# A change to a kernel

A Trainium2 kernel in Tile for eight cores. Each change is traced through the code before it is run; then its result is given, and at the end why.

## The inputs

From the reference program:

~~~python
D_MODEL = 2048
BATCH = 1
SEQ = 256
DEPTH = 2
N_EVEN = (DEPTH + 1) // 2
N_ODD = DEPTH // 2
D_FF = 256 * ((8 * D_MODEL + 3 * 256 - 1) // (3 * 256))
A_WIDTH = D_MODEL
A_CHUNK = 128
A_GROUP = 128
A_HEADS = A_WIDTH // A_GROUP
B_HEAD_DIM = 64
B_WIDTH = D_MODEL
B_HEADS = B_WIDTH // B_HEAD_DIM
B_GROUPS = 4
B_HPG = B_HEADS // B_GROUPS
B_STATE = 128
B_CONV = 4
B_CHUNK = 128
B_CONV_CH = B_WIDTH + 2 * B_GROUPS * B_STATE
AB_IN = 2 * A_WIDTH + B_WIDTH + B_CONV_CH + B_HEADS
AB_MIX = A_WIDTH + B_WIDTH
ATT_HEAD_DIM = 128
N_ATT_HEADS = D_MODEL // ATT_HEAD_DIM
D_HEADS = N_ATT_HEADS // 4
C_HEADS = N_ATT_HEADS - D_HEADS
C_WIDTH = C_HEADS * ATT_HEAD_DIM
D_WIDTH = D_HEADS * ATT_HEAD_DIM
CD_IN = 3 * (C_WIDTH + D_WIDTH)
CD_MIX = C_WIDTH + D_WIDTH
C_QBLOCK = 128
MOBA_BLOCK = 256
MOBA_TOPK = 3
MOBA_QSUB = 32
kernel_name = "hybrid_gmlp_ssd_stickbreak_moba_block"
~~~

The reference program's inputs, by name, type and shape, before any split over the cores:

~~~text
x: bfloat16 [1, 256, 2048]
c: bfloat16 [1, 2048]
norm_mix_g: bfloat16 [2, 2048]
norm_ffn_g: bfloat16 [2, 2048]
ada_w: bfloat16 [2, 2048, 12288]
ada_b: bfloat16 [2, 12288]
ffn_w_gate: bfloat16 [2, 2048, 5632]
ffn_w_up: bfloat16 [2, 2048, 5632]
ffn_w_down: bfloat16 [2, 5632, 2048]
ab_w_in: bfloat16 [1, 2048, 9248]
ab_w_out: bfloat16 [1, 4096, 2048]
gm_ln_g: bfloat16 [1, 2048]
gm_ln_b: bfloat16 [1, 2048]
gm_w_s: bfloat16 [1, 16, 128, 128]
gm_b_s: bfloat16 [1, 16, 128]
ssd_conv_w: bfloat16 [1, 4, 3072]
ssd_conv_b: bfloat16 [1, 3072]
ssd_dt_bias: bfloat16 [1, 32]
ssd_a_log: bfloat16 [1, 32]
ssd_d: bfloat16 [1, 32]
ssd_norm_g: bfloat16 [1, 2048]
cd_w_in: bfloat16 [1, 2048, 6144]
cd_w_out: bfloat16 [1, 2048, 2048]
moba_q_norm_g: bfloat16 [1, 128]
moba_k_norm_g: bfloat16 [1, 128]
~~~

## The kernel

This version passes the check below. Parts that the changes do not touch are left out, as marked.

~~~python
import numpy as np
import concourse.bass as bass
from concourse import mybir
BF = mybir.dt.bfloat16
F32 = mybir.dt.float32
ALU = mybir.AluOpType
AF = mybir.ActivationFunctionType
AX = mybir.AxisListType
G8 = [list(range(8))]
AXES = ("core_a", "core_b", "hbm")
D = 2048
EPS = 1e-6
NEG_BIG = -1e30
NAD = 4
SCALE = 128 ** -0.5
def input_shard_spec():
    return {
        "ffn_w_gate": (None, None, AXES),
        "ffn_w_up": (None, None, AXES),
        "ffn_w_down": (None, AXES, None),
        "cd_w_out": (None, AXES, None),
        "gm_w_s": (None, AXES, None, None),
# ... lines 23 to 33 left out
def kernel(tc, ins, outs):
# ... lines 35 to 37 left out
    es = ExitStack()
    with es:
# ... lines 40 to 44 left out
        def C(name, shape, dt=F32):
            return cst.tile(shape, dt, name=name)
        ALIAS = {"M": "w_t", "xtok": "wtt", "xc": "qk", "yo": "qksq", "lm": "sg",
                 "nsq": "sq", "vsq": "sq", "ysq": "sq", "yat": "ya", "xb": "yb", "fin": "vn"}
        ONE = {"sg", "e_t", "spt", "cbm", "w_t", "wtt", "qksq", "xw"}
        def W(name, shape, dt=F32):
            tag = ALIAS.get(name, name)
            return wk.tile(shape, dt, name=name, tag=tag, bufs=1 if tag in ONE else 2)
        def MM(name):
            return pmm.tile([128, 512], F32, name=name, tag="mm")
        def SM(name, shape=(128, 512), dt=F32):
            return psm.tile(list(shape), dt, name=name, tag="sm")
        pid = sp.partition_id()
        sp256 = sp.snap(pid * 256)
        sp128g = sp.snap((pid // 2) * 128)
        isd = pid // 6
        cdq = sp.snap(pid * 256 + isd * 3072)
        cdk = sp.snap(pid * 256 + isd * 2048)
        cdv = sp.snap(pid * 256 + isd * 1024)
        sp4 = sp.snap(pid * 4)
        last = []
        small = []
        def wdma(out, in_):
            i = sp.dma_start(out=out, in_=in_)
            if len(last) >= 3:
                tc.add_manual_dep(i.ins, last[-3].ins.name,
                                  mybir.DependencyInfo(mybir.DependencyClass.Sync, mybir.DependencyReason.DATA),
                                  reason="pace")
            last.append(i)
            for _ in range(2):
                if small:
                    small.pop(0)()
            return i
        def wa(name):
            return wp.tile([128, 2048], BF, name=name, tag="wa", bufs=14)
        def wd(name):
            return wp.tile([128, 2048], BF, name=name, tag="wd", bufs=NAD)
        def kview(w2d):
            return w2d.rearrange("(k p) n -> p k n", p=128)
# ... lines 84 to 91 left out
        def later(out, in_):
            small.append(lambda: sp.dma_start(out=out, in_=in_))
        V2 = C("V2", [12, 256], BF)
# ... lines 95 to 103 left out
        h4 = C("h4", [128, 12], BF)
# ... lines 105 to 119 left out
        SEL = C("SEL", [128, 8])
# ... lines 121 to 123 left out
        id_f = C("id_f", [128, 128])
# ... lines 125 to 129 left out
        tri2 = C("tri2", [128, 128])
        pool_e.affine_select(out=tri2[:], in_=ones_f[:], pattern=[[-1, 128]], compare_op=ALU.is_ge,
                             fill=0.0, base=0, channel_multiplier=1)
        id_b = C("id_b", [128, 128], BF)
# ... lines 134 to 140 left out
        L = {}
        def kview(w2d):
            return w2d.rearrange("(k p) n -> p k n", p=128)
        def load256(src, off, name, alloc):
            t = []
            for q in range(2):
                w = alloc(name)
                wdma(w[:].rearrange("p (k n) -> p k n", k=8), src[:, 8 * q:8 * q + 8, bass.ds(off, 256)])
                t.append(w)
            return t
        def ada_load(l, c):
            L["ada", l, c] = load256(kview(ins["ada_w"][l]), sp256 + c * 2048, "ada", wd)
        def gu_load(l):
            t = []
            gv = kview(ins["ffn_w_gate"][l])
            uv = kview(ins["ffn_w_up"][l])
            for q in range(8):
                w = wp.tile([128, 2, 1408], BF, name="wg", tag="wg", bufs=8)
                wdma(w[:, :, 0:704], gv[:, 2 * q:2 * q + 2, :])
                wdma(w[:, :, 704:1408], uv[:, 2 * q:2 * q + 2, :])
                t.append(w)
            L["gu", l] = t
        def down_load(l):
            t = []
            for i in range(6):
                w = wa("wdn")
                if i == 0:
                    wdma(w[64:128, :], ins["ffn_w_down"][l][0:64, :])
                else:
                    wdma(w[:], ins["ffn_w_down"][l][128 * i - 64:128 * i + 64, :])
                t.append(w)
            L["down", l] = t
        ada_load(0, 1)
        ada_load(0, 0)
        abw = kview(ins["ab_w_in"][0])
        L["v"] = load256(abw, sp256 + 2048, "abw", wa)
        L["xs"] = load256(abw, sp256 + 6144, "abw", wa)
        t = []
        for q in range(2):
            w = wa("abw")
            v = w[:].rearrange("p (k s n) -> p k s n", k=8, s=2)
            for s_ in range(2):
                wdma(v[:, :, s_, :], abw[:, 8 * q:8 * q + 8, bass.ds(sp128g + 8192 + 512 * s_, 128)])
            t.append(w)
        L["bc"] = t
        wdt = C("wdt", [128, 16, 4], BF)
        wdma(wdt[:], abw[:, :, bass.ds(sp4 + 9216, 4)])
        L["u"] = load256(abw, sp256, "abw", wa)
        L["z"] = load256(abw, sp256 + 4096, "abw", wa)
        L["about"] = []
        for kt in range(4):
            w = wa("abo")
            off = (2048 if kt >= 2 else 0) + 128 * (kt % 2)
            wdma(w[:], ins["ab_w_out"][0][bass.ds(sp256 + off, 128), :])
            L["about"].append(w)
        while small:
            small.pop(0)()
        for c in (2, 4, 3):
            ada_load(0, c)
        gu_load(0)
        down_load(0)
        ada_load(0, 5)
        for c in (1, 0, 2, 4, 3, 5):
            ada_load(1, c)
        cdw = kview(ins["cd_w_in"][0])
        L["k"] = load256(cdw, cdk + 1536, "cdw", wa)
        L["q"] = load256(cdw, cdq, "cdw", wa)
        L["vv"] = load256(cdw, cdv + 3072, "cdw", wa)
        L["cdout"] = []
        for i in range(2):
            w = wa("cdo")
            wdma(w[:], ins["cd_w_out"][0][128 * i:128 * i + 128, :])
            L["cdout"].append(w)
        gu_load(1)
        down_load(1)
        ugf, ug, rd, lnx, ybx = [], [], [], [], []
        for h in range(2):
            ugf.append(C(f"ug{h}", [128, 8, 130]))
            ug.append(ugf[h][:].bitcast(BF))
            rd.append(C(f"rd{h}", [128, 8, 256], BF))
            lnx.append(C(f"lnx{h}", [128, 8, 2]))
            ybx.append(C(f"ybx{h}", [128, 8, 1]))
        cc = es.enter_context(tc.collective(replica_groups=G8, sems=22,
                                            shared_outs=[t_[:] for t_ in ugf + rd + lnx + ybx]))
        es.enter_context(tc.manual_schedule(engines={mybir.EngineType.PE, mybir.EngineType.Pool}))
        sem_i = [0]
        def send(dst, src, **kw):
            s_ = cc.sems[sem_i[0]]
            sem_i[0] += 1
            inc = cc.remote_dma_broadcast_einops(dst, src, remote_sem=s_, **kw)
            cc.wait_inc(s_, inc, acquire=[dst])
        def weave(dense, *sides):
            sides = list(sides)
            for _ in dense:
                for g in list(sides):
                    if next(g, "end") == "end":
                        sides.remove(g)
        def drain(*gens):
            gens = list(gens)
            while gens:
                for g in list(gens):
                    if next(g, "end") == "end":
                        gens.remove(g)
        def seq(*gens):
            for g in gens:
                yield from g
        pc = SM("pc", [128, 512], BF)
        pe.transpose(pc[:, 0:16], cT[:], id_b[0:16, 0:16])
        cact = C("cact", [128, 16], BF)
        act.activation(out=cact[:], in_=pc[:, 0:16], func=AF.Silu)
        vec1 = C("vec1", [128, 2, 16])
        pv = SM("pv", [128, 512], BF)
        for j in range(2):
            pe.transpose(pv[:, 16 * j:16 * j + 16], V1[:, 128 * j:128 * j + 128], id_b[0:16, 0:16])
        dve.tensor_copy(out=vec1[:], in_=pv[:, 0:32].rearrange("p (j n) -> p j n", j=2))
        xo = C("xo", [128, 2, 256])
        for h in range(2):
            px = SM("px", [128, 512], BF)
            for j in range(2):
                pe.transpose(px[:, 128 * j:128 * j + 128], xt[:, h, 128 * j:128 * j + 128], id_b[:])
# ... lines 261 to 264 left out
        gate1 = C("gate1", [128, 2, 2, 2])
        def ada_mm(l, c):
            t = L["ada", l, c]
            ps = SM("pada")
            for j in range(2):
                for k in range(16):
                    pe.matmul(ps[:, j:j + 1], t[k // 8][:, (k % 8) * 256 + 128 * j:(k % 8) * 256 + 128 * j + 128],
                              cact[:, k:k + 1], start=(k == 0), stop=(k == 15))
                yield
            dve.tensor_tensor(out=mods[:, l, c, :].unsqueeze(2), in0=ps[:, 0:2].unsqueeze(2),
                              in1=vec1[:, :, 6 * l + c:6 * l + c + 1], op=ALU.add)
            w = 1 if c >= 3 else 0
            if c % 3 == 1:
                row = 12 + 2 * w + l
                dve.scalar_tensor_tensor(out=gsc[:, l, w, :].unsqueeze(2), in0=mods[:, l, c, :].unsqueeze(2), scalar=1.0,
                                         in1=vec1[:, :, row:row + 1], op0=ALU.add, op1=ALU.mult)
            elif c % 3 == 2:
                dve.tensor_scalar(out=gate1[:, l, w, :], in0=mods[:, l, c, :], scalar1=1.0, scalar2=None, op0=ALU.add)
        def norm_send(l, w, h):
            ts = slice(128 * h, 128 * h + 128)
            payf = W("pay", [128, 130])
            pay = payf[:].bitcast(BF)
            sq = W("nsq", [128, 2, 128], BF)
            dve.tensor_scalar(out=pay[:, 0:128], in0=xo[:, 0, ts], scalar1=gsc[:, l, w, 0:1], scalar2=None, op0=ALU.mult)
            act.activation(out=sq[:], in_=xo[:, :, ts], func=AF.Square)
            act.mul(out=pay[:, 129:257], in_=xo[:, 1, ts], mul=gsc[:, l, w, 1:2])
            for j in range(2):
                dve.tensor_copy(out=pay[:, 129 * j + 128:129 * j + 129], in_=mods[:, l, 3 * w, j:j + 1])
            yield
            ps = SM("pns")
            for j in range(2):
                pe.matmul(ps[:, 0:1], sq[:, j, :], onec[:, 0:1], start=(j == 0), stop=(j == 1))
            dve.tensor_copy(out=payf[:, 129:130], in_=ps[:, 0:1])
            send(ugf[h][:], payf[:], repeat="R p f -> S p R f")
        drain(ada_mm(0, 1))
        drain(ada_mm(0, 0))
        for h in range(2):
            drain(norm_send(0, 0, h))
        vec2 = C("vec2", [128, 2, 12])
        pv2 = SM("pv2", [128, 512], BF)
        for j in range(2):
            pe.transpose(pv2[:, 16 * j:16 * j + 12], V2[:, 128 * j:128 * j + 128], id_b[0:12, 0:12])
        dve.tensor_copy(out=vec2[:], in_=pv2[:, 0:32].rearrange("p (j n) -> p j n", j=2)[:, :, 0:12])
        cdiag = C("cdiag", [128, 4, 4, 128], BF)
        for t in range(4):
            for k in range(4):
                col = vec2[:, t, 1 + k:2 + k] if t < 2 else vec2[:, t - 2, 6 + k:7 + k]
                dve.tensor_scalar(out=cdiag[:, t, k, :], in0=id_b[:], scalar1=col, scalar2=None, op0=ALU.mult)
        def convb(t):
            return vec2[:, t, 5:6] if t < 2 else vec2[:, t - 2, 10:11]
        h4f = C("h4f", [128, 12])
        dve.tensor_copy(out=h4f[:], in_=h4[:])
        an = C("an", [128, 4])
        act.activation(out=an[:], in_=h4f[:, 4:8], func=AF.Exp)
        dve.tensor_scalar(out=an[:], in0=an[:], scalar1=-1.0, scalar2=None, op0=ALU.mult)
        dskip = C("dskip", [128, 4, 128], BF)
        for hd in range(4):
            dve.tensor_scalar(out=dskip[:, hd, :], in0=id_b[:], scalar1=h4f[:, 8 + hd:9 + hd], scalar2=None, op0=ALU.mult)
        wT = C("wT", [128, 2, 128], BF)
        def spatial():
            pw = SM("pw", [128, 512], BF)
            for j in range(2):
                pe.transpose(pw[:, 128 * j:128 * j + 128], gws[:, j, :], id_b[:])
            for j in range(2):
                dve.tensor_tensor(out=wT[:, j, :], in0=pw[:, 128 * j:128 * j + 128], in1=tri_f[:], op=ALU.mult)
            yield
        NEGF = C("NEGF", [128, 256])
        dve.memset(NEGF[:, 0:128], 0.0)
        dve.scalar_tensor_tensor(out=NEGF[:, 128:256], in0=id_f[:], scalar=SEL[:, 1:2], in1=tri2[:],
                                 op0=ALU.mult, op1=ALU.subtract)
        dve.tensor_scalar(out=NEGF[:, 128:256], in0=NEGF[:, 128:256], scalar1=1.0, scalar2=NEG_BIG,
                          op0=ALU.add, op1=ALU.mult)
        gqk = C("gqk", [128, 1])
        dve.tensor_tensor(out=gqk[:], in0=vec2[:, 0, 11:12], in1=vec2[:, 1, 11:12], op=ALU.mult)
        dve.tensor_scalar(out=gqk[:], in0=gqk[:], scalar1=SEL[:, 0:1], scalar2=SEL[:, 1:2], op0=ALU.mult, op1=ALU.add)
        def rsq_col(src_ap, n, scale, eps, name):
            t = W(name + "t", [128, n])
            dve.tensor_scalar(out=t[:], in0=src_ap, scalar1=scale, scalar2=eps, op0=ALU.mult, op1=ALU.add)
            r = W(name + "r", [128, n])
            pool_e.tensor_tensor(out=r[:], in0=t[:], in1=mhalf[:, 0:n], op=ALU.pow)
            return r
        def bc_diag(col):
            dg = W("dg", [128, 128])
            dve.tensor_scalar(out=dg[:], in0=id_f[:], scalar1=col, scalar2=None, op0=ALU.mult)
            return dg
        def bc_mm(dg):
            ps = SM("pbc")
            pe.matmul(ps[:, 0:128], ones_f[:], dg[:], start=True, stop=True)
            return ps
        def rs_begin(h):
            ss = W("nss", [128, 1])
            dve.tensor_reduce(out=ss[:], in_=ugf[h][:, :, 129:130].rearrange("p r o -> p (r o)"), axis=AX.X, op=ALU.add)
            r = rsq_col(ss[:], 1, 1.0 / D, EPS, "nr")
            return r, bc_diag(r[:])
        def rs_end(dg):
            ps = bc_mm(dg)
            bc = W("nbc", [128, 128])
            act.copy(out=bc[:], in_=ps[:, 0:128])
            return bc
        def mv(h, k, n=129):
            return ug[h][:, k // 2, 129 * (k % 2):129 * (k % 2) + n]
        def scaled(ps, n, bc):
            pv_ = ps[:, 0:129 * n].rearrange("p (n f) -> p n f", n=n)
            t = W("ev", [128, 3, 128])
            dve.tensor_tensor(out=t[:, 0:n, :], in0=pv_[:, :, 0:128], in1=bc[:].unsqueeze(1).broadcast_to([128, n, 128]),
                              op=ALU.mult)
            sh = W("evs", [128, 3])
            act.copy(out=sh[:, 0:n].unsqueeze(2), in_=pv_[:, :, 128:129])
            return t, sh
        def fin2(ps, bc, out, func=AF.Identity):
            t, sh = scaled(ps, 2, bc)
            for j in range(2):
                act.activation(out=out[:, j, :], in_=t[:, j, :], func=func, bias=sh[:, j:j + 1])
        def proj2(h, wt, name, out):
            ps = MM(name)
            for j in range(2):
                for k in range(16):
                    c0 = (k % 8) * 256 + 128 * j
                    pe.matmul(ps[:, 129 * j:129 * j + 129], wt[k // 8][:, c0:c0 + 128], mv(h, k),
                              start=(k == 0), stop=(k == 15))
                yield
            out.append(ps)
        def out_proj(h, kts, split):
            src = W("a2as", [128, 16, 128], BF)
            banks = [MM("po") for _ in range(4)]
            def mm(g, m, i):
                wt, mvv = kts[i]
                p0 = 64 if mvv.shape[0] == 64 else 0
                c0 = (4 * g + m) * 128
                pe.matmul(banks[g][:, 128 * m:128 * m + 128], wt[p0:128, c0:c0 + 128], mvv,
                          start=(i == 0 and (m == 0 or split == 0)), stop=(i == len(kts) - 1 and (m == 3 or split == 0)))
            for g in range(4):
                for m in range(4):
                    for i in range(split):
                        mm(g, m, i)
                if split:
                    yield
            for g in range(4):
                for m in range(4):
                    for i in range(split, len(kts)):
                        mm(g, m, i)
                o = src[:, 4 * g:4 * g + 4, :].rearrange("p a t -> p (a t)")
                if g % 2 == 0:
                    act.copy(out=o, in_=banks[g][:])
                else:
                    dve.tensor_copy(out=o, in_=banks[g][:])
                yield
            send(rd[h][:].rearrange("p r (j t) -> p r j t", j=2), src[:].rearrange("p (s j) t -> p s j t", j=2),
                 rearrange="R p S j t -> S p R j t")
        def resid(l, w, h):
# ... lines 415 to 421 left out
            yield
        def chain(l, w, h, delay):
            for _ in range(delay):
                yield
            yield from resid(l, w, h)
            yield from norm_send(l + w, 1 - w, h)
        S = [dict(), dict()]
        xraw = C("xraw", [128, 4, 259], BF)
        dve.memset(xraw[:, :, 0:3], 0.0)
        dtb2 = C("dtb2", [128, 4])
        def need(d, *keys):
            while not all(k in d for k in keys):
                yield
        def ab_v(h):
            s = S[h]
            s["r"], dg = rs_begin(h)
            o = []
            yield from proj2(h, L["v"], "pv1", o)
            s["bc"] = rs_end(dg)
            vT = W("vT", [128, 2, 128], BF)
            fin2(o[0], s["bc"], vT, AF.Gelu_apprx_tanh)
            vsq = W("vsq", [128, 2, 128], BF)
            act.activation(out=vsq[:], in_=vT[:], func=AF.Square)
            s["vT"], s["vsq"] = vT, vsq
        def ab_xs(h):
            o = []
            yield from proj2(h, L["xs"], "pxs", o)
            fin2(o[0], S[h]["bc"], xraw[:, 0:2, 3 + 128 * h:131 + 128 * h])
        def ab_bc(h):
            o = []
            yield from proj2(h, L["bc"], "pbc", o)
            fin2(o[0], S[h]["bc"], xraw[:, 2:4, 3 + 128 * h:131 + 128 * h])
        def ab_dt(h):
            s = S[h]
            pd = SM("pdt")
            if h == 0:
                for k in range(16):
                    pe.matmul(pd[:, 4:8], mv(0, k)[:, 128:129].broadcast_to([128, 128]), wdt[:, k, :],
                              start=(k == 0), stop=(k == 15))
                dve.tensor_tensor(out=dtb2[:], in0=pd[:, 4:8], in1=h4f[:, 0:4], op=ALU.add)
            for k in range(16):
                pe.matmul(pd[:, 0:4], mv(h, k, 128), wdt[:, k, :], start=(k == 0), stop=(k == 15))
            dtr = W("dtr", [128, 4])
            dve.scalar_tensor_tensor(out=dtr[:], in0=pd[:, 0:4], scalar=s["r"][:], in1=dtb2[:], op0=ALU.mult, op1=ALU.add)
            s["dtr"] = dtr
            yield
        def ab_u(h):
            o = []
            yield from proj2(h, L["u"], "pu", o)
            gu = W("guT", [128, 2, 128], BF)
            fin2(o[0], S[h]["bc"], gu, AF.Gelu_apprx_tanh)
            S[h]["gu"] = gu
        def ab_z(h):
            o = []
            yield from proj2(h, L["z"], "pz", o)
            sz = W("szT", [128, 2, 128], BF)
            fin2(o[0], S[h]["bc"], sz, AF.Silu)
            S[h]["sz"] = sz
        Ssb = C("Ssb", [128, 256], BF)
        def ssd(h):
            s = S[h]
            yield from need(s, "dtr")
            xc = W("xc", [128, 4, 128], BF)
            pcv = SM("pcv")
            for t in range(4):
                for k in range(4):
                    pe.matmul(pcv[:, 128 * t:128 * t + 128], cdiag[:, t, k, :], xraw[:, t, 128 * h + k:128 * h + k + 128],
                              start=(k == 0), stop=(k == 3))
            for t in range(4):
                act.activation(out=xc[:, t, :], in_=pcv[:, 128 * t:128 * t + 128], func=AF.Silu, bias=convb(t))
            BT, CT = xc[:, 2, :], xc[:, 3, :]
            dtr = s["dtr"]
            ab_ = W("dab", [128, 4])
            dve.scalar_tensor_tensor(out=ab_[:], in0=dtr[:], scalar=-1.0, in1=dtr[:], op0=ALU.mult, op1=ALU.min)
            act.activation(out=ab_[:], in_=ab_[:], func=AF.Exp)
            act.activation(out=ab_[:], in_=ab_[:], func=AF.Ln, bias=1.0)
            dt = W("dt", [128, 4])
            dve.scalar_tensor_tensor(out=dt[:], in0=dtr[:], scalar=0.0, in1=ab_[:], op0=ALU.max, op1=ALU.add)
            adt = W("adt", [128, 4])
            dve.tensor_tensor(out=adt[:], in0=dt[:], in1=an[:], op=ALU.mult)
            yield
            yield
            pa = SM("pa")
            pe.matmul(pa[:, 0:4], tri_f[:], adt[:], start=True, stop=True)
            acum = W("acum", [128, 4])
            dve.tensor_copy(out=acum[:], in_=pa[:, 0:4])
            pab = SM("pab")
            for hd in range(4):
                pe.matmul(pab[:, 128 * hd:128 * hd + 128], adt[:, hd:hd + 1].broadcast_to([128, 128]), tri_f[:],
                          start=True, stop=True)
            sg = W("sg", [128, 4, 128])
# ... lines 513 to 535 left out
            M = W("M", [128, 4, 128], BF)
# ... lines 537 to 539 left out
            if h == 0:
                xw = W("xw", [128, 4, 64], BF)
                dve.tensor_tensor(out=xw[:], in0=xtok[:, 0:256].rearrange("p (h c) -> p h c", h=4),
                                  in1=wst[:].unsqueeze(2).broadcast_to([128, 4, 64]), op=ALU.mult)
            yield
            yield
            py = SM("py")
            if h == 1:
                pyo = SM("pyo")
                pe.matmul(pyo[:, 0:256], CT, Ssb[:], start=True, stop=True)
                yo = W("yo", [128, 4, 64])
                dve.tensor_tensor(out=yo[:], in0=pyo[:, 0:256].rearrange("p (h c) -> p h c", h=4),
                                  in1=eac[:].unsqueeze(2).broadcast_to([128, 4, 64]), op=ALU.mult)
            for hd in range(4):
                cs = slice(64 * hd, 64 * hd + 64)
                pe.matmul(py[:, cs], M[:, hd, :], xtok[:, cs], start=True, stop=False)
                pe.matmul(py[:, cs], dskip[:, hd, :], xtok[:, cs], start=False, stop=True)
            ytok = W("ytok", [128, 256], BF)
            if h == 0:
                dve.tensor_copy(out=ytok[:], in_=py[:, 0:256])
                pst = SM("pst")
                pe.matmul(pst[:, 0:256], xtok[:, 256:384], xw[:].rearrange("p h c -> p (h c)"), start=True, stop=True)
                act.copy(out=Ssb[:], in_=pst[:, 0:256])
            else:
                dve.tensor_tensor(out=ytok[:], in0=py[:, 0:256], in1=yo[:].rearrange("p h c -> p (h c)"), op=ALU.add)
            yield
            yield from need(s, "sz")
            pyt = SM("pyt", [128, 512], BF)
            for j in range(2):
                pe.transpose(pyt[:, 128 * j:128 * j + 128], ytok[:, 128 * j:128 * j + 128], id_b[:])
            yz = W("yz", [128, 2, 128], BF)
            dve.tensor_tensor(out=yz[:], in0=pyt[:, 0:256].rearrange("p (j t) -> p j t", j=2), in1=s["sz"][:], op=ALU.mult)
            ysq = W("ysq", [128, 2, 128], BF)
            act.activation(out=ysq[:], in_=yz[:], func=AF.Square)
            yield
            pys = SM("pys")
            for j in range(2):
                pe.matmul(pys[:, 0:1], ysq[:, j, :], onec[:, 0:1], start=(j == 0), stop=(j == 1))
# ... lines 578 to 617 left out
            dve.tensor_tensor(out=ya[:], in0=pm[:, 0:256].rearrange("p (j t) -> p j t", j=2), in1=s["gu"][:], op=ALU.mult)
            s["ya"] = ya
        def yb_fin(h):
            s = S[h]
            yield from need(s, "yz")
            yield
            ss = W("yss", [128, 1])
            dve.tensor_reduce(out=ss[:], in_=ybx[h][:].rearrange("p r o -> p (r o)"), axis=AX.X, op=ALU.add)
            r = rsq_col(ss[:], 1, 1.0 / D, EPS, "yr")
            dg = bc_diag(r[:])
            yield
            ps = bc_mm(dg)
            yb = W("yb", [128, 2, 128], BF)
            for j in range(2):
                dve.scalar_tensor_tensor(out=yb[:, j, :], in0=s["yz"][:, j, :], scalar=vec2[:, j, 0:1], in1=ps[:, 0:128],
                                         op0=ALU.mult, op1=ALU.mult)
            s["yb"] = yb
        def ab_out(h):
            s = S[h]
            kts = [(L["about"][j], s["ya"][:, j, :]) for j in range(2)]
            kts += [(L["about"][2 + j], s["yb"][:, j, :]) for j in range(2)]
            yield from out_proj(h, kts, 2)
        acts = [None, None]
        def ffn_up(l, h):
            r, dg = rs_begin(h)
            bc = None
            sg = W("sgt", [128, 6, 128], BF)
            a = W("act", [128, 6, 128], BF)
            for tiles in ((0, 1, 2), (5, 6, 7), (3, 4), (8, 9, 10)):
                n = len(tiles)
                ps = MM("pgu")
                for i in range(n):
                    c0 = tiles[i] * 128
                    for k in range(16):
                        pe.matmul(ps[:, 129 * i:129 * i + 129], L["gu", l][k // 2][:, k % 2, c0:c0 + 128], mv(h, k),
                                  start=(k == 0), stop=(k == 15))
                    if i < n - 1:
                        yield
                if bc is None:
                    bc = rs_end(dg)
                t, sh = scaled(ps, n, bc)
                for i, c in enumerate(tiles):
                    if c <= 5:
                        act.activation(out=sg[64:128, c, :], in_=t[0:64, i, :], func=AF.Silu, bias=sh[0:64, i:i + 1])
                    if c <= 4:
                        act.activation(out=sg[0:64, c + 1, :], in_=t[64:128, i, :], func=AF.Silu, bias=sh[64:128, i:i + 1])
                    if c >= 5:
                        p0 = 64 if c == 5 else 0
                        dve.scalar_tensor_tensor(out=a[p0:128, c - 5, :], in0=t[p0:128, i, :], scalar=sh[p0:128, i:i + 1],
                                                 in1=sg[p0:128, c - 5, :], op0=ALU.add, op1=ALU.mult)
                yield
            acts[h] = a
        def ffn_down(l, h):
            kts = [(L["down", l][i], acts[h][64 if i == 0 else 0:128, i, :]) for i in range(6)]
            yield from out_proj(h, kts, 3)
        kall = C("kall", [128, 2, 256], BF)
        vtok = [C(f"vtok{h}", [128, 2, 128], BF) for h in range(2)]
        A = [dict(), dict()]
        def cd_proj(h):
            s = A[h]
            ts = slice(128 * h, 128 * h + 128)
            r, dg = rs_begin(h)
            o = []
            yield from proj2(h, L["k"], "pk", o)
            bc = rs_end(dg)
            qk = W("qk", [128, 4, 128], BF)
            fin2(o[0], bc, qk[:, 2:4, :])
            yield from proj2(h, L["q"], "pq", o)
            fin2(o[1], bc, qk[:, 0:2, :])
            sq = W("qksq", [128, 4, 128], BF)
            act.activation(out=sq[:], in_=qk[:], func=AF.Square)
            s["sq"], s["qk"] = sq, qk
            yield from proj2(h, L["vv"], "pvv", o)
            vr = W("vraw", [128, 2, 128], BF)
            fin2(o[2], bc, vr)
            s["vr"] = vr
        def attn(h):
# ... lines 695 to 715 left out
            K = 128 * (h + 1)
# ... lines 717 to 736 left out
            P = e
# ... lines 738 to 777 left out
        def cd_out(h):
            yield from out_proj(h, [(L["cdout"][i], A[h]["y"][:, i, :]) for i in range(2)], 0)
        def final(h, delay):
            for _ in range(delay):
                yield
            yield from resid(1, 1, h)
            xb = W("xb", [128, 2, 128], BF)
            dve.tensor_copy(out=xb[:], in_=xo[:, :, 128 * h:128 * h + 128])
            yield
            pf = SM("pfin", [128, 512], BF)
            for j in range(2):
                pe.transpose(pf[:, 128 * j:128 * j + 128], xb[:, j, :], id_b[:])
            fin = W("fin", [128, 128])
            act.copy(out=fin[:].bitcast(BF), in_=pf[:, 0:256])
            send(ugf[h][:, :, 0:128], fin[:], repeat="R p f -> S p R f")
            sp.dma_start(out=outs[0][0][128 * h:128 * h + 128, :].rearrange("p (r f) -> p r f", r=8),
                         in_=ug[h][:, :, 0:256])
        s0, s1, g0, g1 = ssd(0), ssd(1), gmlp(0), gmlp(1)
        y0, y1 = yb_fin(0), yb_fin(1)
        weave(seq(ab_v(0), ab_v(1), ab_xs(0), ab_bc(0), ab_dt(0), ab_xs(1), ab_bc(1), ab_dt(1), spatial(), ab_u(0), ab_z(0),
                  ab_u(1), ab_z(1)), g0, g1, s0, s1, y0, y1)
        drain(s0, g0, y0)
        weave(ab_out(0), s1, g1, y1)
        drain(ada_mm(0, 2), s1, g1, y1)
        drain(ab_out(1))
        drain(ada_mm(0, 4))
        drain(ada_mm(0, 3))
        drain(chain(0, 0, 0, 0))
        def ffn_stage(l, fill, n0, n1):
            weave(ffn_up(l, 0), chain(l, 0, 1, 1))
            weave(ffn_down(l, 0))
            weave(ffn_up(l, 1), n0, fill)
            drain(n0)
            weave(ffn_down(l, 1), fill)
            drain(fill)
        fill = seq(ada_mm(0, 5), *[ada_mm(1, c) for c in (1, 0, 2, 4, 3, 5)])
        ffn_stage(0, fill, chain(0, 1, 0, 6), None)
        a0, a1 = attn(0), attn(1)
        c1 = chain(0, 1, 1, 0)
        weave(cd_proj(0), a0)
        drain(c1)
        weave(cd_proj(1), a0, a1)
        drain(a0)
        weave(cd_out(0), a1)
        drain(a1)
        drain(cd_out(1))
        drain(chain(1, 0, 0, 0))
        ffn_stage(1, iter(()), final(0, 7), None)
        drain(final(1, 0))
~~~

## The check

Each version is built for the chip and then run in the instruction-level simulator with its race detector on. The run must end, and the outputs must be finite and agree with the reference within bounds. A version can fail by a data race, a semaphore race, a deadlock, NaN or inf, wrong values, a read of memory that it has not written, or a refusal by the build. The simulator fills memory that was never written with NaN and refuses most reads of bytes that still belong to an earlier tile. Tile gives a tile its slot at its first write; tiles of one tag take their slots in the order in which the code first writes them, while other ready work may be reordered; a deadlock over slots is found when the kernel is built. The race detector takes semaphore waits and drains, with what follows from them, as order. Queue order serves between TensorE's matmuls and transposes, except in the row-tile case below; on another engine it does not order a compute instruction's write after an earlier compute instruction's read, whatever the distance. It also counts as data races, when nothing orders them, two engines on one PSUM bank and 32-partition quadrant, reads included; two matmuls from different row tiles of one tiling mode into one bank and quadrant; and two Pool instructions in which different Q7 cores both read or both write the same 16 partitions, the cores being counted from each operand's start partition. A wait on an engine's compute instruction covers its earlier compute instructions. Most reads of SBUF or PSUM bytes last written under another tensor's name are refused, padding included.

## Change 1, to the kernel above

~~~diff
--- before.py
+++ after.py
@@ -64,14 +64,18 @@
         sp4 = sp.snap(pid * 4)
         last = []
         small = []
-        def wdma(out, in_):
+        def wdma(out, in_, cost=0.8):
             i = sp.dma_start(out=out, in_=in_)
-            if len(last) >= 3:
-                tc.add_manual_dep(i.ins, last[-3].ins.name,
-                                  mybir.DependencyInfo(mybir.DependencyClass.Sync, mybir.DependencyReason.DATA),
-                                  reason="pace")
-            last.append(i)
-            for _ in range(2):
+            tot = 0.0
+            for j in range(len(last) - 1, -1, -1):
+                tot += last[j][1]
+                if tot >= 2.9:
+                    tc.add_manual_dep(i.ins, last[j][0].ins.name,
+                                      mybir.DependencyInfo(mybir.DependencyClass.Sync, mybir.DependencyReason.DATA),
+                                      reason="pace")
+                    break
+            last.append((i, cost))
+            for _ in range(1):
                 if small:
                     small.pop(0)()
             return i
@@ -145,7 +149,9 @@
             t = []
             for q in range(2):
                 w = alloc(name)
-                wdma(w[:].rearrange("p (k n) -> p k n", k=8), src[:, 8 * q:8 * q + 8, bass.ds(off, 256)])
+                v = w[:].rearrange("p (k n) -> p k n", k=8)
+                for e in range(2):
+                    wdma(v[:, 4 * e:4 * e + 4, :], src[:, 8 * q + 4 * e:8 * q + 4 * e + 4, bass.ds(off, 256)])
                 t.append(w)
             return t
         def ada_load(l, c):
@@ -156,8 +162,8 @@
             uv = kview(ins["ffn_w_up"][l])
             for q in range(8):
                 w = wp.tile([128, 2, 1408], BF, name="wg", tag="wg", bufs=8)
-                wdma(w[:, :, 0:704], gv[:, 2 * q:2 * q + 2, :])
-                wdma(w[:, :, 704:1408], uv[:, 2 * q:2 * q + 2, :])
+                wdma(w[:, :, 0:704], gv[:, 2 * q:2 * q + 2, :], 1.1)
+                wdma(w[:, :, 704:1408], uv[:, 2 * q:2 * q + 2, :], 1.1)
                 t.append(w)
             L["gu", l] = t
         def down_load(l):
@@ -167,7 +173,7 @@
                 if i == 0:
                     wdma(w[64:128, :], ins["ffn_w_down"][l][0:64, :])
                 else:
-                    wdma(w[:], ins["ffn_w_down"][l][128 * i - 64:128 * i + 64, :])
+                    wdma(w[:], ins["ffn_w_down"][l][128 * i - 64:128 * i + 64, :], 1.6)
                 t.append(w)
             L["down", l] = t
         ada_load(0, 1)
@@ -180,7 +186,7 @@
             w = wa("abw")
             v = w[:].rearrange("p (k s n) -> p k s n", k=8, s=2)
             for s_ in range(2):
-                wdma(v[:, :, s_, :], abw[:, 8 * q:8 * q + 8, bass.ds(sp128g + 8192 + 512 * s_, 128)])
+                wdma(v[:, :, s_, :], abw[:, 8 * q:8 * q + 8, bass.ds(sp128g + 8192 + 512 * s_, 128)], 1.5)
             t.append(w)
         L["bc"] = t
         wdt = C("wdt", [128, 16, 4], BF)
@@ -191,7 +197,7 @@
         for kt in range(4):
             w = wa("abo")
             off = (2048 if kt >= 2 else 0) + 128 * (kt % 2)
-            wdma(w[:], ins["ab_w_out"][0][bass.ds(sp256 + off, 128), :])
+            wdma(w[:], ins["ab_w_out"][0][bass.ds(sp256 + off, 128), :], 1.6)
             L["about"].append(w)
         while small:
             small.pop(0)()
@@ -200,7 +206,7 @@
         gu_load(0)
         down_load(0)
         ada_load(0, 5)
-        for c in (1, 0, 2, 4, 3, 5):
+        for c in (1, 0):
             ada_load(1, c)
         cdw = kview(ins["cd_w_in"][0])
         L["k"] = load256(cdw, cdk + 1536, "cdw", wa)
@@ -209,10 +215,13 @@
         L["cdout"] = []
         for i in range(2):
             w = wa("cdo")
-            wdma(w[:], ins["cd_w_out"][0][128 * i:128 * i + 128, :])
+            wdma(w[:], ins["cd_w_out"][0][128 * i:128 * i + 128, :], 1.6)
             L["cdout"].append(w)
+        for c in (2, 4, 3):
+            ada_load(1, c)
         gu_load(1)
         down_load(1)
+        ada_load(1, 5)
         ugf, ug, rd, lnx, ybx = [], [], [], [], []
         for h in range(2):
             ugf.append(C(f"ug{h}", [128, 8, 130]))
@@ -222,7 +231,8 @@
             ybx.append(C(f"ybx{h}", [128, 8, 1]))
         cc = es.enter_context(tc.collective(replica_groups=G8, sems=22,
                                             shared_outs=[t_[:] for t_ in ugf + rd + lnx + ybx]))
-        es.enter_context(tc.manual_schedule(engines={mybir.EngineType.PE, mybir.EngineType.Pool}))
+        es.enter_context(tc.manual_schedule(engines={mybir.EngineType.PE, mybir.EngineType.Pool, mybir.EngineType.DVE,
+                                                   mybir.EngineType.Activation}))
         sem_i = [0]
         def send(dst, src, **kw):
             s_ = cc.sems[sem_i[0]]
@@ -247,7 +257,12 @@
         pc = SM("pc", [128, 512], BF)
         pe.transpose(pc[:, 0:16], cT[:], id_b[0:16, 0:16])
         cact = C("cact", [128, 16], BF)
-        act.activation(out=cact[:], in_=pc[:, 0:16], func=AF.Silu)
+        cth = C("cth", [128, 16])
+        chf = C("chf", [128, 16])
+        act.preload_act_table_set("gelu_apprx_tanh_and_others")
+        act.activation(out=cth[:], in_=pc[:, 0:16], func=AF.Tanh, scale=0.5)
+        dve.tensor_scalar(out=chf[:], in0=pc[:, 0:16], scalar1=0.5, scalar2=None, op0=ALU.mult)
+        dve.scalar_tensor_tensor(out=cact[:], in0=cth[:], scalar=1.0, in1=chf[:], op0=ALU.add, op1=ALU.mult)
         vec1 = C("vec1", [128, 2, 16])
         pv = SM("pv", [128, 512], BF)
         for j in range(2):
@@ -301,27 +316,30 @@
         for h in range(2):
             drain(norm_send(0, 0, h))
         vec2 = C("vec2", [128, 2, 12])
-        pv2 = SM("pv2", [128, 512], BF)
-        for j in range(2):
-            pe.transpose(pv2[:, 16 * j:16 * j + 12], V2[:, 128 * j:128 * j + 128], id_b[0:12, 0:12])
-        dve.tensor_copy(out=vec2[:], in_=pv2[:, 0:32].rearrange("p (j n) -> p j n", j=2)[:, :, 0:12])
         cdiag = C("cdiag", [128, 4, 4, 128], BF)
-        for t in range(4):
-            for k in range(4):
-                col = vec2[:, t, 1 + k:2 + k] if t < 2 else vec2[:, t - 2, 6 + k:7 + k]
-                dve.tensor_scalar(out=cdiag[:, t, k, :], in0=id_b[:], scalar1=col, scalar2=None, op0=ALU.mult)
+        h4f = C("h4f", [128, 12])
+        an = C("an", [128, 4])
+        dskip = C("dskip", [128, 4, 128], BF)
+        wT = C("wT", [128, 2, 128], BF)
+        cbh = C("cbh", [128, 4])
         def convb(t):
             return vec2[:, t, 5:6] if t < 2 else vec2[:, t - 2, 10:11]
-        h4f = C("h4f", [128, 12])
-        dve.tensor_copy(out=h4f[:], in_=h4[:])
-        an = C("an", [128, 4])
-        act.activation(out=an[:], in_=h4f[:, 4:8], func=AF.Exp)
-        dve.tensor_scalar(out=an[:], in0=an[:], scalar1=-1.0, scalar2=None, op0=ALU.mult)
-        dskip = C("dskip", [128, 4, 128], BF)
-        for hd in range(4):
-            dve.tensor_scalar(out=dskip[:, hd, :], in0=id_b[:], scalar1=h4f[:, 8 + hd:9 + hd], scalar2=None, op0=ALU.mult)
-        wT = C("wT", [128, 2, 128], BF)
-        def spatial():
+        def mixer_consts():
+            pv2 = SM("pv2", [128, 512], BF)
+            for j in range(2):
+                pe.transpose(pv2[:, 16 * j:16 * j + 12], V2[:, 128 * j:128 * j + 128], id_b[0:12, 0:12])
+            dve.tensor_copy(out=vec2[:], in_=pv2[:, 0:32].rearrange("p (j n) -> p j n", j=2)[:, :, 0:12])
+            for t in range(4):
+                for k in range(4):
+                    col = vec2[:, t, 1 + k:2 + k] if t < 2 else vec2[:, t - 2, 6 + k:7 + k]
+                    dve.tensor_scalar(out=cdiag[:, t, k, :], in0=id_b[:], scalar1=col, scalar2=None, op0=ALU.mult)
+                dve.tensor_scalar(out=cbh[:, t:t + 1], in0=convb(t), scalar1=0.5, scalar2=None, op0=ALU.mult)
+            dve.tensor_copy(out=h4f[:], in_=h4[:])
+            yield
+        def mixer_consts2():
+            for hd in range(4):
+                dve.tensor_scalar(out=dskip[:, hd, :], in0=id_b[:], scalar1=h4f[:, 8 + hd:9 + hd], scalar2=None,
+                                  op0=ALU.mult)
             pw = SM("pw", [128, 512], BF)
             for j in range(2):
                 pe.transpose(pw[:, 128 * j:128 * j + 128], gws[:, j, :], id_b[:])
@@ -329,14 +347,15 @@
                 dve.tensor_tensor(out=wT[:, j, :], in0=pw[:, 128 * j:128 * j + 128], in1=tri_f[:], op=ALU.mult)
             yield
         NEGF = C("NEGF", [128, 256])
-        dve.memset(NEGF[:, 0:128], 0.0)
-        dve.scalar_tensor_tensor(out=NEGF[:, 128:256], in0=id_f[:], scalar=SEL[:, 1:2], in1=tri2[:],
-                                 op0=ALU.mult, op1=ALU.subtract)
-        dve.tensor_scalar(out=NEGF[:, 128:256], in0=NEGF[:, 128:256], scalar1=1.0, scalar2=NEG_BIG,
-                          op0=ALU.add, op1=ALU.mult)
         gqk = C("gqk", [128, 1])
-        dve.tensor_tensor(out=gqk[:], in0=vec2[:, 0, 11:12], in1=vec2[:, 1, 11:12], op=ALU.mult)
-        dve.tensor_scalar(out=gqk[:], in0=gqk[:], scalar1=SEL[:, 0:1], scalar2=SEL[:, 1:2], op0=ALU.mult, op1=ALU.add)
+        def attn_consts():
+            dve.memset(NEGF[:, 0:128], 0.0)
+            dve.scalar_tensor_tensor(out=NEGF[:, 128:256], in0=id_f[:], scalar=SEL[:, 1:2], in1=tri2[:],
+                                     op0=ALU.mult, op1=ALU.subtract)
+            dve.tensor_scalar(out=NEGF[:, 128:256], in0=NEGF[:, 128:256], scalar1=1.0, scalar2=NEG_BIG,
+                              op0=ALU.add, op1=ALU.mult)
+            dve.tensor_tensor(out=gqk[:], in0=vec2[:, 0, 11:12], in1=vec2[:, 1, 11:12], op=ALU.mult)
+            dve.tensor_scalar(out=gqk[:], in0=gqk[:], scalar1=SEL[:, 0:1], scalar2=SEL[:, 1:2], op0=ALU.mult, op1=ALU.add)
         def rsq_col(src_ap, n, scale, eps, name):
             t = W(name + "t", [128, n])
             dve.tensor_scalar(out=t[:], in0=src_ap, scalar1=scale, scalar2=eps, op0=ALU.mult, op1=ALU.add)
@@ -466,16 +485,27 @@
             s["dtr"] = dtr
             yield
         def ab_u(h):
-            o = []
-            yield from proj2(h, L["u"], "pu", o)
+            S[h]["pu"] = []
+            yield from proj2(h, L["u"], "pu", S[h]["pu"])
+        def ab_u_act(h):
             gu = W("guT", [128, 2, 128], BF)
-            fin2(o[0], S[h]["bc"], gu, AF.Gelu_apprx_tanh)
+            fin2(S[h]["pu"][0], S[h]["bc"], gu, AF.Gelu_apprx_tanh)
             S[h]["gu"] = gu
+            return
+            yield
         def ab_z(h):
             o = []
             yield from proj2(h, L["z"], "pz", o)
             sz = W("szT", [128, 2, 128], BF)
-            fin2(o[0], S[h]["bc"], sz, AF.Silu)
+            zt = W("zt", [128, 2, 128])
+            t, sh = scaled(o[0], 2, S[h]["bc"])
+            shh = W("shh", [128, 2])
+            dve.tensor_scalar(out=shh[:], in0=sh[:, 0:2], scalar1=0.5, scalar2=None, op0=ALU.mult)
+            for j in range(2):
+                act.activation(out=zt[:, j, :], in_=t[:, j, :], func=AF.Tanh, bias=shh[:, j:j + 1], scale=0.5)
+            dve.tensor_tensor(out=t[:, 0:2, :], in0=t[:, 0:2, :], in1=sh[:, 0:2].unsqueeze(2).broadcast_to([128, 2, 128]),
+                              op=ALU.add)
+            dve.scalar_tensor_tensor(out=sz[:], in0=zt[:], scalar=1.0, in1=t[:, 0:2, :], op0=ALU.add, op1=ALU.mult)
             S[h]["sz"] = sz
         Ssb = C("Ssb", [128, 256], BF)
         def ssd(h):
@@ -487,8 +517,25 @@
                 for k in range(4):
                     pe.matmul(pcv[:, 128 * t:128 * t + 128], cdiag[:, t, k, :], xraw[:, t, 128 * h + k:128 * h + k + 128],
                               start=(k == 0), stop=(k == 3))
+            cvt = W("cvt", [128, 4, 128])
+            cvh = W("cvh", [128, 4, 128])
             for t in range(4):
-                act.activation(out=xc[:, t, :], in_=pcv[:, 128 * t:128 * t + 128], func=AF.Silu, bias=convb(t))
+                cs = slice(128 * t, 128 * t + 128)
+                act.activation(out=cvt[:, t, :], in_=pcv[:, cs], func=AF.Tanh, bias=cbh[:, t:t + 1], scale=0.5)
+                dve.tensor_scalar(out=cvh[:, t, :], in0=pcv[:, cs], scalar1=0.5, scalar2=cbh[:, t:t + 1],
+                                  op0=ALU.mult, op1=ALU.add)
+            for t in range(2):
+                ts2 = slice(2 * t, 2 * t + 2)
+                dve.scalar_tensor_tensor(out=xc[:, ts2, :], in0=cvt[:, ts2, :], scalar=1.0, in1=cvh[:, ts2, :],
+                                         op0=ALU.add, op1=ALU.mult)
+            if h == 1:
+                act.preload_act_table_set("natural_log_exp_and_others")
+                act.activation(out=an[:], in_=h4f[:, 4:8], func=AF.Exp)
+                dve.tensor_scalar(out=an[:], in0=an[:], scalar1=-1.0, scalar2=None, op0=ALU.mult)
+            s["xc"] = xc
+            if h == 1:
+                yield
+            yield from need(S[1], "xc")
             BT, CT = xc[:, 2, :], xc[:, 3, :]
             dtr = s["dtr"]
             ab_ = W("dab", [128, 4])
@@ -499,7 +546,6 @@
             dve.scalar_tensor_tensor(out=dt[:], in0=dtr[:], scalar=0.0, in1=ab_[:], op0=ALU.max, op1=ALU.add)
             adt = W("adt", [128, 4])
             dve.tensor_tensor(out=adt[:], in0=dt[:], in1=an[:], op=ALU.mult)
-            yield
             yield
             pa = SM("pa")
             pe.matmul(pa[:, 0:4], tri_f[:], adt[:], start=True, stop=True)
@@ -543,6 +589,8 @@
                                   in1=wst[:].unsqueeze(2).broadcast_to([128, 4, 64]), op=ALU.mult)
             yield
             yield
+            if h == 1:
+                yield from need(S[0], "S")
             py = SM("py")
             if h == 1:
                 pyo = SM("pyo")
@@ -560,6 +608,7 @@
                 pst = SM("pst")
                 pe.matmul(pst[:, 0:256], xtok[:, 256:384], xw[:].rearrange("p h c -> p (h c)"), start=True, stop=True)
                 act.copy(out=Ssb[:], in_=pst[:, 0:256])
+                s["S"] = True
             else:
                 dve.tensor_tensor(out=ytok[:], in0=py[:, 0:256], in1=yo[:].rearrange("p h c -> p (h c)"), op=ALU.add)
             yield
@@ -568,7 +617,8 @@
             for j in range(2):
                 pe.transpose(pyt[:, 128 * j:128 * j + 128], ytok[:, 128 * j:128 * j + 128], id_b[:])
             yz = W("yz", [128, 2, 128], BF)
-            dve.tensor_tensor(out=yz[:], in0=pyt[:, 0:256].rearrange("p (j t) -> p j t", j=2), in1=s["sz"][:], op=ALU.mult)
+            dve.scalar_tensor_tensor(out=yz[:], in0=pyt[:, 0:256].rearrange("p (j t) -> p j t", j=2), scalar=0.5,
+                                     in1=s["sz"][:], op0=ALU.mult, op1=ALU.mult)
             ysq = W("ysq", [128, 2, 128], BF)
             act.activation(out=ysq[:], in_=yz[:], func=AF.Square)
             yield
@@ -638,35 +688,52 @@
             kts += [(L["about"][2 + j], s["yb"][:, j, :]) for j in range(2)]
             yield from out_proj(h, kts, 2)
         acts = [None, None]
-        def ffn_up(l, h):
+        GROUPS = ((0, 1, 2), (5, 6, 7), (3, 4), (8, 9, 10))
+        def up_evac(h, tiles, ps, bc, sg, a):
+            n = len(tiles)
+            t, sh = scaled(ps, n, bc)
+            for i, c in enumerate(tiles):
+                if c <= 5:
+                    act.activation(out=sg[64:128, c, :], in_=t[0:64, i, :], func=AF.Silu, bias=sh[0:64, i:i + 1])
+                if c <= 4:
+                    act.activation(out=sg[0:64, c + 1, :], in_=t[64:128, i, :], func=AF.Silu, bias=sh[64:128, i:i + 1])
+                if c >= 5:
+                    p0 = 64 if c == 5 else 0
+                    dve.scalar_tensor_tensor(out=a[p0:128, c - 5, :], in0=t[p0:128, i, :], scalar=sh[p0:128, i:i + 1],
+                                             in1=sg[p0:128, c - 5, :], op0=ALU.add, op1=ALU.mult)
+        def ffn_up(l, h, kouter):
             r, dg = rs_begin(h)
             bc = None
             sg = W("sgt", [128, 6, 128], BF)
             a = W("act", [128, 6, 128], BF)
-            for tiles in ((0, 1, 2), (5, 6, 7), (3, 4), (8, 9, 10)):
-                n = len(tiles)
-                ps = MM("pgu")
-                for i in range(n):
-                    c0 = tiles[i] * 128
-                    for k in range(16):
-                        pe.matmul(ps[:, 129 * i:129 * i + 129], L["gu", l][k // 2][:, k % 2, c0:c0 + 128], mv(h, k),
-                                  start=(k == 0), stop=(k == 15))
-                    if i < n - 1:
+            acts[h] = a
+            def mm(ps, i, c, k, start, stop):
+                pe.matmul(ps[:, 129 * i:129 * i + 129], L["gu", l][k // 2][:, k % 2, 128 * c:128 * c + 128], mv(h, k),
+                          start=start, stop=stop)
+            if kouter:
+                banks = [MM("pgu") for _ in range(4)]
+                for k in range(16):
+                    for ps, tiles in zip(banks, GROUPS):
+                        for i, c in enumerate(tiles):
+                            mm(ps, i, c, k, k == 0 and i == 0, k == 15 and i == len(tiles) - 1)
+                    if k == 3:
+                        bc = rs_end(dg)
+                    if k % 2 == 1:
                         yield
-                if bc is None:
-                    bc = rs_end(dg)
-                t, sh = scaled(ps, n, bc)
-                for i, c in enumerate(tiles):
-                    if c <= 5:
-                        act.activation(out=sg[64:128, c, :], in_=t[0:64, i, :], func=AF.Silu, bias=sh[0:64, i:i + 1])
-                    if c <= 4:
-                        act.activation(out=sg[0:64, c + 1, :], in_=t[64:128, i, :], func=AF.Silu, bias=sh[64:128, i:i + 1])
-                    if c >= 5:
-                        p0 = 64 if c == 5 else 0
-                        dve.scalar_tensor_tensor(out=a[p0:128, c - 5, :], in0=t[p0:128, i, :], scalar=sh[p0:128, i:i + 1],
-                                                 in1=sg[p0:128, c - 5, :], op0=ALU.add, op1=ALU.mult)
-                yield
-            acts[h] = a
+                for ps, tiles in zip(banks, GROUPS):
+                    up_evac(h, tiles, ps, bc, sg, a)
+            else:
+                for tiles in GROUPS:
+                    ps = MM("pgu")
+                    for i, c in enumerate(tiles):
+                        for k in range(16):
+                            mm(ps, i, c, k, k == 0, k == 15)
+                        if i < len(tiles) - 1:
+                            yield
+                    if bc is None:
+                        bc = rs_end(dg)
+                    up_evac(h, tiles, ps, bc, sg, a)
+                    yield
         def ffn_down(l, h):
             kts = [(L["down", l][i], acts[h][64 if i == 0 else 0:128, i, :]) for i in range(6)]
             yield from out_proj(h, kts, 3)
@@ -792,35 +859,53 @@
             send(ugf[h][:, :, 0:128], fin[:], repeat="R p f -> S p R f")
             sp.dma_start(out=outs[0][0][128 * h:128 * h + 128, :].rearrange("p (r f) -> p r f", r=8),
                          in_=ug[h][:, :, 0:256])
+        def take(gen, n):
+            for _ in range(n):
+                if next(gen, "end") == "end":
+                    return
+                yield
         s0, s1, g0, g1 = ssd(0), ssd(1), gmlp(0), gmlp(1)
         y0, y1 = yb_fin(0), yb_fin(1)
-        weave(seq(ab_v(0), ab_v(1), ab_xs(0), ab_bc(0), ab_dt(0), ab_xs(1), ab_bc(1), ab_dt(1), spatial(), ab_u(0), ab_z(0),
-                  ab_u(1), ab_z(1)), g0, g1, s0, s1, y0, y1)
+        weave(seq(ab_v(0), mixer_consts(), ab_v(1), ab_xs(0), ab_bc(0), ab_dt(0), ab_xs(1), ab_bc(1), ab_dt(1),
+                  mixer_consts2(), ab_u(0), ab_u(1), ab_u_act(0), ab_u_act(1), ab_z(0), ab_z(1)), g0, g1, s0, s1, y0, y1)
+        weave(ada_mm(0, 2), s0, g0, y0, s1, g1, y1)
         drain(s0, g0, y0)
         weave(ab_out(0), s1, g1, y1)
-        drain(ada_mm(0, 2), s1, g1, y1)
-        drain(ab_out(1))
-        drain(ada_mm(0, 4))
-        drain(ada_mm(0, 3))
-        drain(chain(0, 0, 0, 0))
-        def ffn_stage(l, fill, n0, n1):
-            weave(ffn_up(l, 0), chain(l, 0, 1, 1))
-            weave(ffn_down(l, 0))
-            weave(ffn_up(l, 1), n0, fill)
-            drain(n0)
-            weave(ffn_down(l, 1), fill)
-            drain(fill)
-        fill = seq(ada_mm(0, 5), *[ada_mm(1, c) for c in (1, 0, 2, 4, 3, 5)])
-        ffn_stage(0, fill, chain(0, 1, 0, 6), None)
+        weave(ada_mm(0, 4), s1, g1, y1)
+        weave(ada_mm(0, 3), s1, g1, y1)
+        drain(s1, g1, y1)
+        weave(ab_out(1), chain(0, 0, 0, 2))
+        act.preload_act_table_set("silu_and_others")
+        weave(ffn_up(0, 0, True), chain(0, 0, 1, 1))
+        u1 = ffn_up(0, 1, False)
+        weave(take(u1, 6))
+        drain(ffn_down(0, 0))
+        c0, c1 = chain(0, 1, 0, 3), chain(0, 1, 1, 0)
+        f = seq(ada_mm(0, 5), ada_mm(1, 1), ada_mm(1, 0))
+        weave(u1, f)
+        weave(ffn_down(0, 1), f, c0)
+        drain(f, c0)
+        attn_consts()
+        act.preload_act_table_set("natural_log_exp_and_others")
         a0, a1 = attn(0), attn(1)
-        c1 = chain(0, 1, 1, 0)
         weave(cd_proj(0), a0)
         drain(c1)
         weave(cd_proj(1), a0, a1)
         drain(a0)
         weave(cd_out(0), a1)
+        f = seq(ada_mm(1, 2), ada_mm(1, 4), ada_mm(1, 3))
+        c0 = chain(1, 0, 0, 6)
+        weave(f, a1)
         drain(a1)
         drain(cd_out(1))
-        drain(chain(1, 0, 0, 0))
-        ffn_stage(1, iter(()), final(0, 7), None)
+        drain(c0)
+        act.preload_act_table_set("silu_and_others")
+        weave(ffn_up(1, 0, True), chain(1, 0, 1, 1))
+        u1 = ffn_up(1, 1, False)
+        weave(take(u1, 6))
+        drain(ffn_down(1, 0))
+        f0 = final(0, 4)
+        weave(u1, ada_mm(1, 5))
+        weave(ffn_down(1, 1), f0)
+        drain(f0)
         drain(final(1, 0))
~~~

### Trace

**Step 1. The hunks in order.**
- `wdma`: takes a cost; the pace edge goes to the load at which the summed cost reaches 2.9; one small load is popped per call, not two.
- `load256`: each `wa`/`wd` tile is loaded by two half DMAs. Costs are added elsewhere.
- Load order: `ada_load(1, ...)` is split as (1,0), then (2,4,3) after `cdout`, then 5 last.
- `manual_schedule` gains DVE and Activation.
- `cact`: Silu becomes Tanh; new `cth`, `chf`.
- Constants move into `mixer_consts`, `mixer_consts2`, `attn_consts`; new `cbh`.
- `ab_u` is split from `ab_u_act`; `ab_z` uses tanh, with new tags `zt`, `shh`.
- `ssd`: new tags `cvt`, `cvh`; `an` is computed in half 1; waits on `xc` and `S`; one yield fewer; `yz` gains 0.5.
- `ffn_up` gains `kouter`, four `mm` banks at once.
- The tail is re-woven with `take`.

**Step 2. Load order and slots.** Tag `wd` has 4 buffers, two adas. Loads run (0,1)(0,0)(0,2)(0,4)(0,3)(0,5)(1,1)(1,0)(1,2)(1,4)(1,3)(1,5). The `ada_mm` calls run in exactly that order. Does a pace edge close a cycle? (1,0) waits for `ada_mm(0,5)`, woven with `u1`; behind it come the k, q, v loads, first needed by `cd_proj(0)`, later. (1,3) waits for `ada_mm(1,2)`, emitted after `cd_out(0)`; gu(1) behind it is needed only afterwards. `wa` has 14 slots: 14 for the first mixer, down(0) on v/xs/bc, k/q/vv/cdout on u/z/about, down(1) on down(0). All releases precede the needs. The half slices `4 * e:4 * e + 4` cover 0..7.

**Step 3. Arithmetic.** `cact` = (tanh(x/2)+1)·x/2, which is silu. Convolution: tanh(p/2 + `cbh`) plus 1, times `cvh` = p/2 + b/2: silu(p+b). `sz` = (tanh+1)·(t+sh) is twice silu, and `yz` multiplies by `scalar=0.5`. The values agree. ScalarE and VectorE both read `pcv` and `pc`; these are pairs on one tensor in one bank, which Tile serialises. Each VectorE instruction has one PSUM input, as the Trainium skill's PSUM page requires.

**Step 4. Moved constants: is anything read before it is written?** `mixer_consts()` follows `ab_v(0)` without a yield between, so `vec2`, `cdiag`, `cbh`, `h4f` precede `ab_dt(0)` and `ssd`. `an` is written by `ssd(1)` before `s["xc"] = xc`; its readers sit behind `need(S[1], "xc")`. `dskip` and `wT` keep the place of `spatial()`. `attn_consts()` runs before `attn`. `Ssb` is read after `need(S[0], "S")`. The reads of `wT` in gmlp are left out; its place in the weave is nearly unchanged.

**Step 5. The two ssd halves against the single buffers.** After `ab_dt(1)` yields, s0 still waits; s1 runs its convolution, sets `xc`, yields. Next round (at `mixer_consts2`) both do `adt`; next round both do `pa`. The halves now go in step, s0 first within each round. `M` (tag `w_t`) and `xtok` (tag `wtt`) have one buffer. So M(1)'s first write stands in code before the `py` matmuls that read M(0), two yields later. With the queues in code order, does this close a cycle?

The writer of xtok(1) or M(1) waits for `py`(0) and `pst`(0) on TensorE. Those need M(0), xtok(0), `xw`(0) and `dskip`, all emitted earlier. `pst`(0) is emitted after `ytok`'s copy but does not read it. TensorE work between is `ab_u` matmuls, which read `ug` and weights; `pu`(0), `pu`(1), `pz`(0), `pz`(1) are four `mm` tiles, and `out_proj` already needs four. TensorE can therefore reach `py`(0), release both slots, and let half 1 go on. What could spoil it is the number of `sm` banks and the left-out parts of ssd and gmlp. No cycle is printed; this remains the largest doubt.

**Step 6. Two-buffer tags in the mixer.** `xc` shares `qk`: two tiles, two halves. `ysq` shares `sq`: two live at once. `nbc` holds bc(0) and bc(1) through `ab_z`. `yo` exists only in half 1. `cvt`, `cvh`, `zt` are read in the step that writes them. These fit.

**Step 7. `kouter`.** Each bank has at most 3·129 = 387 columns. Start is set only at k=0, i=0, clearing the whole bank's bits; i=1,2 at k=0 find clear bits and overwrite, then k=1..15 accumulate. At k=15 all stop. The skill's PSUM page gives this idiom: `first_mm` on the first matmul only, disjoint columns. `up_evac` comes after k=15, and `bc` is made at k=3.

**Step 8. `take(u1, 6)`.** Group (0,1,2) yields 3 times, (5,6,7) 3 times; u1 stops with no bank open. `ffn_down(0, 0)` then takes four. The remaining yields are 2+3 = 5. `acts[0]` and `acts[1]` are distinct tiles of tag `act`.

**Step 9. Sides not drained after a weave.** `weave(ab_out(1), chain(0, 0, 0, 2))` offers 8 rounds; the chain needs 2 + R + 2, R being resid's yields, so R ≤ 4. `chain(0, 0, 1, 1)` gets 8 rounds and needs R + 3. resid shows one yield; seven of its lines are left out. `ada_mm(1, 5)` needs 3 of 5. With R near 1 all end.

**Step 10. Gates and remote writes.** `chain(0, 1, 0, 3)` reads `gate1` from (0,5) and `gsc` from (1,1),(1,0): f uses 7 calls, 5 beside u1 and 2 in the next weave, before the chain's delay ends. `final(0, 4)` follows (1,5). A send into `ugf[0]` follows a resid that needed every peer's `rd[0]`, itself sent after that peer's `ug[0]` matmuls; `rd` reuse follows the peers' norm sends likewise. Printed norm, out and final sends make 18; the printed `send` calls do not include gmlp's, and 22 semaphores are unchanged with no send added.

**Step 11. Space.** New SBUF is about 10 KiB per partition (`cvt` 4, `cvh` 4, `zt` 2); the total cannot be formed.

**Step 12. Weighing.** No certain fault is found. The riskiest new access is M(1)/xtok(1) into the single slots while `py`(0) is still to come; it is closed by `py`(0) and `pst`(0) reading only tiles emitted earlier. If the version fails, a slot deadlock there is the likeliest way, then lack of space. The forecast is a pass.

Verdict before the run: it passes the check (chance of passing: 62 in 100).

### Result

The version passed the check.

## Why change 1 passed

A near version read memory that it had not written, or went out of bounds:

~~~text
concourse.bass_interp.WorkerFailure: Worker process crashed during simulation: 1 (exit code 1), 2 (exit code 1), 3 (exit code 1), 4 (exit code 1), 5 (exit code 1), 6 (exit code 1), 7 (exit code 1), 8 (exit code 1)
Worker 1 raised RuntimeError: Attempt to read data for sbuf tensor an_501 (id: 121) accessed memory that's uninitialized
(The other workers' errors are in this exception's `raised`, and on stderr.)
~~~

From that version to this one:

~~~diff
--- before.py
+++ after.py
@@ -529,10 +529,12 @@
                 dve.scalar_tensor_tensor(out=xc[:, ts2, :], in0=cvt[:, ts2, :], scalar=1.0, in1=cvh[:, ts2, :],
                                          op0=ALU.add, op1=ALU.mult)
-            s["xc"] = xc
-            yield from need(S[1], "xc")
-            if h == 0:
+            if h == 1:
                 act.preload_act_table_set("natural_log_exp_and_others")
                 act.activation(out=an[:], in_=h4f[:, 4:8], func=AF.Exp)
                 dve.tensor_scalar(out=an[:], in0=an[:], scalar1=-1.0, scalar2=None, op0=ALU.mult)
+            s["xc"] = xc
+            if h == 1:
+                yield
+            yield from need(S[1], "xc")
             BT, CT = xc[:, 2, :], xc[:, 3, :]
             dtr = s["dtr"]
@@ -588,4 +590,6 @@
             yield
             yield
+            if h == 1:
+                yield from need(S[0], "S")
             py = SM("py")
             if h == 1:
@@ -605,4 +609,5 @@
                 pe.matmul(pst[:, 0:256], xtok[:, 256:384], xw[:].rearrange("p h c -> p (h c)"), start=True, stop=True)
                 act.copy(out=Ssb[:], in_=pst[:, 0:256])
+                s["S"] = True
             else:
                 dve.tensor_tensor(out=ytok[:], in0=py[:, 0:256], in1=yo[:].rearrange("p h c -> p (h c)"), op=ALU.add)
~~~

The place that the near version broke is `an`. The change moves its writers out of straight-line setup into the `ssd` generators, so whether it is written before it is read depends on whether its write is emitted before the flag `s["xc"]` that releases its readers.

In the near version half 1 set `s["xc"]`, passed `need(S[1], "xc")` at once because its own key was then present, and went straight on to the `adt` product that reads `an`. The writer stood under `if h == 0:` behind the same wait, and `weave` had already given half 0 its turn in that round. The read was thus emitted before any write. The message says that `an_501` was read uninitialized; it names no instruction, but in the code the `adt` product of half 1 is the first read of `an` to be emitted, ahead of the writer.

Here the writer runs under `if h == 1:` before `s["xc"] = xc`. Both halves reach `adt` only past that key, so either order is safe.

The extra `yield` in half 1 lets half 0 go first in the next round. `yield from need(S[0], "S")` puts half 1's read of `Ssb` after the copy that fills it; no run shown isolates that line.

The deciding rule, that a VectorE product such as `adt`'s may not read unwritten bytes, comes from the stated check and the message; the emission order comes from the code. The old kernel wrote `an` before any `ssd` generator ran.

On a chip. No chip run of this version is shown, and a pass in the simulator leaves that open.

The trace in hindsight. The forecast was right. Step 4 decided it: it names the write of `an` before `s["xc"] = xc` and the readers behind `need(S[1], "xc")`, which rules out the very fault of the near version. It ranked this below the slot question, however.

Step 1's "one yield fewer" is false for half 1: one fixed yield after `adt` goes, and `if h == 1: yield` adds one, so only half 0 has one fixed yield fewer. Step 4's "keep the place" holds for `wT` alone: `dskip` moved there from straight-line setup, still ahead of its readers. Step 7's "At k=15 all stop" is false: `k == 15 and i == len(tiles) - 1` sets stop only on the last tile of each bank. Step 10's `gsc` "from (1,1),(1,0)" is half wrong: (1,1) writes `gsc`, while (1,0) writes only `mods`, which `norm_send` also reads.

Step 5's doubt, a deadlock over `w_t` and `wtt`, and step 11's doubt about space are settled by the pass for this build. Step 5 rested on left-out parts of ssd and gmlp; step 9 guessed resid's yields as "near 1"; step 4 left gmlp's read of `wT` open.

To carry over. When straight-line setup of a shared tile moves into one of several interleaved generators, check that its write is emitted before the flag that releases every reader, including the generator that sets the flag and passes its own wait at once.
